# A change to a kernel

A Trainium2 kernel in Tile for eight cores. Each change is traced through the code before it is run; then its result is given, and at the end why.

## The inputs

From the reference program:

~~~python
D_MODEL = 1024
BATCH = 1
SEQ = 1024
DEPTH = 2
D_MIX = D_MODEL
DN_HEADS = 4
DN_HEAD_DIM = 128
DN_WIDTH = DN_HEADS * DN_HEAD_DIM
DN_CONV = 4
CHUNK = 64
SC_WIDTH = D_MIX - DN_WIDTH
SC_GROUPS = 4
SC_GROUP_DIM = SC_WIDTH // SC_GROUPS
SC_CONV = 3
D_FF = ((8 * D_MODEL + 3 * 256 - 1) // (3 * 256)) * 256
W_IN_COLS = 4 * DN_WIDTH + 2 * DN_HEADS + 3 * SC_WIDTH
EPS = 1e-6
kernel_name = 'hybrid_gdn_shortconv_swiglu'
_drawn_inputs = setup_float32
def setup_float32(seed: int = 0) -> dict:
    key = jax.random.key(0)
    ks = jax.random.split(key, 16)
    f32 = jnp.float32
    def nrm(k, shape, scale):
        return jax.random.normal(k, shape, f32) * scale
    def gain(k, shape):
        return 1.0 + 0.02 * jax.random.normal(k, shape, f32)
    x = nrm(ks[0], (BATCH, SEQ, D_MODEL), 1.0)
    norm1_g = gain(ks[1], (DEPTH, D_MODEL))
    w_in = nrm(ks[2], (DEPTH, D_MODEL, W_IN_COLS), D_MODEL ** -0.5)
    dn_conv_w = nrm(ks[3], (DEPTH, DN_CONV, 3 * DN_WIDTH), DN_CONV ** -0.5)
    dn_a_log = jnp.log(jax.random.uniform(ks[4], (DEPTH, DN_HEADS), f32, 1.0, 16.0))
    dt = jnp.exp(jax.random.uniform(ks[5], (DEPTH, DN_HEADS), f32, math.log(1e-3), math.log(1e-1)))
    dn_dt_bias = dt + jnp.log(-jnp.expm1(-dt))
    dn_norm_g = gain(ks[6], (DEPTH, DN_HEAD_DIM))
    sc_conv_w = nrm(ks[7], (DEPTH, SC_CONV, SC_WIDTH), SC_CONV ** -0.5)
    sc_norm_g = gain(ks[8], (DEPTH, SC_WIDTH))
    w_out = nrm(ks[9], (DEPTH, D_MIX, D_MODEL), D_MIX ** -0.5)
    norm2_g = gain(ks[10], (DEPTH, D_MODEL))
    ffn_w_gate = nrm(ks[11], (DEPTH, D_MODEL, D_FF), D_MODEL ** -0.5)
    ffn_w_up = nrm(ks[12], (DEPTH, D_MODEL, D_FF), D_MODEL ** -0.5)
    ffn_w_down = nrm(ks[13], (DEPTH, D_FF, D_MODEL), D_FF ** -0.5)
    final_norm_g = gain(ks[14], (D_MODEL,))
    return {'x': x, 'norm1_g': norm1_g, 'w_in': w_in, 'dn_conv_w': dn_conv_w,
            'dn_a_log': dn_a_log, 'dn_dt_bias': dn_dt_bias, 'dn_norm_g': dn_norm_g,
            'sc_conv_w': sc_conv_w, 'sc_norm_g': sc_norm_g, 'w_out': w_out,
            'norm2_g': norm2_g, 'ffn_w_gate': ffn_w_gate, 'ffn_w_up': ffn_w_up,
            'ffn_w_down': ffn_w_down, 'final_norm_g': final_norm_g}
def setup_float32(seed=0):
    import zlib
    import numpy as np
    out = dict(_drawn_inputs(seed))
    spreads = {}
    factors = {'dn_norm_g': 5.197, 'sc_norm_g': 3.296, 'norm2_g': 3.07, 'final_norm_g': 2.871}
    for name, (base, spread) in spreads.items():
        noise = np.random.default_rng([zlib.crc32(name.encode()), seed]).standard_normal(out[name].shape)
        drawn = base * np.exp(spread * noise) if base else spread * noise
        out[name] = __import__('jax').numpy.asarray(drawn.astype(out[name].dtype))
    for name, factor in factors.items():
        out[name] = (out[name] * factor).astype(out[name].dtype)
    return out
def setup_inputs():
    return {k: jnp.asarray(v).astype(jnp.bfloat16) for k, v in setup_float32(0).items()}
~~~

## The kernel

This version passes the check below. Parts that the changes do not touch are left out, as marked.

~~~python
import contextlib
import math
import concourse.bass as bass
from concourse import mybir
from concourse.libnrt import PhysicalAddress, get_dma_mask_from_physical, logical_to_physical_core_id
G8 = [list(range(8))]
AF = mybir.ActivationFunctionType
ALU = mybir.AluOpType
F32 = mybir.dt.float32
BF = mybir.dt.bfloat16
EPS = 1e-6
ET = mybir.EngineType
def input_shard_spec():
    h4 = ("core_a", "core_b")
    a8 = ("core_a", "core_b", "hbm")
    return {
        "dn_a_log": (None, h4),
        "dn_dt_bias": (None, h4),
        "sc_conv_w": (None, None, h4),
        "sc_norm_g": (None, h4),
        "ffn_w_gate": (None, None, a8),
        "ffn_w_up": (None, None, a8),
        "ffn_w_down": (None, a8, None),
    }
T_K, T_Q, T_V, T_Z, T_GC, T_HV, T_GB = range(7)
FT = [(0, 128), (128, 128), (256, 96)]
def kernel(tc, ins, outs):
# ... lines 28 to 42 left out
    ):
        order.enter_context(tc.manual_schedule(engines={ET.PE, ET.Activation, ET.DVE, ET.Pool, ET.SP}))
        def ps(dtype=F32, cols=512, name="ps"):
            return pp.tile([128, cols], dtype, tag="ps", name=name)
        c_one = cp.tile([128, 1], F32, name="c_one")
        dve.memset(c_one[:], 1.0)
        warm = cp.tile([128, 1], F32, name="warm")
        act.activation(warm[:], c_one[:], AF.Exp)
        x_bf = wp.tile([128, 1024], BF, name="x_bf", tag="xbf")
        parn = [cp.tile([128, 128], BF, name=f"parn{i}") for i in range(2)]
        dve.memset(parn[0][:], 0.0)
        dve.memset(parn[1][:], 0.0)
        par = cp.tile([128, 128], BF, name="par")
# ... lines 56 to 61 left out
        hs = cp.tile([128, 4], BF, name="hs")
        def load_params():
            h_pl = nc.gpsimd.partition_id() // 2
            pool.dma_start(out=par[0:24, :], in_=ins["dn_conv_w"][:, :, :].rearrange("l t (j w) -> (l t j) w", j=3)[:, bass.ds(h_pl * 128, 128)])
            pool.dma_start(out=par[24:30, :], in_=ins["sc_conv_w"][:, :, :].rearrange("l t c -> (l t) c"))
            pool.dma_start(out=par[30:32, :], in_=ins["dn_norm_g"][:, :])
            pool.dma_start(out=par[32:34, :], in_=ins["sc_norm_g"][:, :])
            pool.dma_start(out=hs[:, 0:2], in_=ins["dn_a_log"][:, :].flatten().unsqueeze(0).to_broadcast([128, 2]))
            pool.dma_start(out=hs[:, 2:4], in_=ins["dn_dt_bias"][:, :].flatten().unsqueeze(0).to_broadcast([128, 2]))
            pool.dma_start(out=parn[1][16:32, :], in_=ins["norm2_g"][:, :].rearrange("l (k c) -> (l k) c", c=128))
            pool.dma_start(out=parn[1][32:40, :], in_=ins["final_norm_g"][:].rearrange("(k c) -> k c", c=128))
        offs = {T_K: 512, T_Q: 0, T_V: 1024, T_Z: 1536, T_GB: 2056, T_GC: 2568, T_HV: 3080}
        wab8 = [cp.tile([128, 8, 8], BF, name=f"wab8_{l}") for l in range(2)]
        def load_wab(l):
            nc.sync.dma_start(out=wab8[l][:], in_=ins["w_in"][l, :, 2048:2056].rearrange("(k p) c -> p k c", p=128))
        load_wab(0)
        def hold(t, src):
            if src is not None:
                nc.sync.dma_start(out=t, in_=src)
        def load_win(l, t, lo, hi):
            for i in range(lo, hi):
                nc.sync.dma_start(
                    out=t[:, :, i, :],
                    in_=ins["w_in"][l, :, bass.ds(h_sp * 128 + offs[i], 128)].rearrange("(k p) c -> p k c", p=128),
                )
        def win_tile(l):
            return cp.tile([128, 8, 7, 128], BF, name=f"win_{l}", tag="win")
        win = win_tile(0)
        load_win(0, win, 0, 3)
        def load_wout(l, after):
            t = cp.tile([128, 8, 1024], BF, name=f"wout_{l}", tag="wout")
            hold(t[0:1, 0, 0:1], after)
            nc.sync.dma_start(out=t[:], in_=ins["w_out"][l].rearrange("(k p) c -> p k c", p=128))
            return t
        def load_wgu(l, after):
            r = []
            for nm in ("gate", "up"):
                t = cp.tile([128, 8, 352], BF, name=f"w{nm}_{l}", tag="w" + nm)
                hold(t[0:1, 0, 0:1], after)
                nc.sync.dma_start(out=t[:], in_=ins["ffn_w_" + nm][l].rearrange("(k p) c -> p k c", p=128))
                r.append(t)
            return r
        def load_wd(l, after):
            t = cp.tile([128, 3, 1024], BF, name=f"wd_{l}", tag="wd")
            for m, (o, n) in enumerate(FT):
                hold(t[0:1, m, 0:1], after)
                nc.sync.dma_start(out=t[0:n, m, :], in_=ins["ffn_w_down"][l, o : o + n, :])
            return t
        def tri(name, op, base, cm, step, fill, on, dtype):
            t = cp.tile([128, 128], dtype, name=name)
            pool.memset(t[:], on)
            pool.affine_select(out=t[:], in_=t[:], pattern=[[step, 128]], compare_op=op, fill=fill,
                               base=base, channel_multiplier=cm)
            return t
        ident = tri("ident", ALU.is_equal, 0, 1, -1, 0.0, 1.0, BF)
        load_params()
        wab0 = [cp.tile([128, 8, 128], BF, name=f"wab_{l}") for l in range(2)]
        ones = cp.tile([128, 128], BF, name="ones")
        dve.memset(ones[:], 1.0)
        onesm = cp.tile([128, 128], BF, name="onesm")
        dve.memset(onesm[:], 1.0 / 128)
        onese = cp.tile([128, 128], BF, name="onese")
        dve.memset(onese[:], EPS * 128)
        onef = cp.tile([128, 128], F32, name="onef")
        dve.memset(onef[:], 1.0)
        mhalf = cp.tile([128, 4], F32, name="mhalf")
        dve.memset(mhalf[:], -0.5)
        c_eps = cp.tile([128, 1], F32, name="c_eps")
        dve.memset(c_eps[:], EPS)
        c_oeps = cp.tile([128, 1], F32, name="c_oeps")
        dve.memset(c_oeps[:], EPS * 128 * EPS)
        par8 = cp.tile([128, 4, 2], F32, name="par8")
        dve.memset(par8[:, :, 0:1], 1.0)
        dve.memset(par8[:, :, 1:2], 0.0)
        first_half = cp.tile([128, 1], F32, name="first_half")
        dve.tensor_copy(first_half[:], par8[:].rearrange("p a b -> p (a b)")[:, bass.ds(pid_v, 1)])
        identF = cp.tile([128, 128], F32, name="identF")
        dve.tensor_copy(identF[:], ident[:])
        def per_g(shape, name):
            return [cp.tile(shape, BF, name=f"{name}{g}") for g in range(2)]
# ... lines 142 to 145 left out
        ysend = [cp.tile([128, 8, 8, 64], BF, name="ysend")] * 2
        yrecv = [cp.tile([128, 8, 8, 64], BF, name="yrecv")] * 2
        s_all = []
        for l in range(2):
            s_all.append(cp.tile([128, 9, 128], BF, name=f"s_all{l}"))
        osend = cp.tile([128, 2, 8, 64], BF, name="osend")
        orecv = cp.tile([128, 2, 8, 64], BF, name="orecv")
        for g in range(2):
            pool.memset(own8[g][:, :, :, 0:3], 0.0)
        def norm_sq(g):
            sq = rp.tile([128, 512], BF, name="sq", tag="sq")
            act.activation(sq[:], x[:, g].rearrange("p k t -> p (k t)"), AF.Square)
            return sq
        def norm_gain(g, col):
            xg = rp.tile([128, 8, 64], F32, name="xg", tag="xg")
            pool.tensor_tensor(xg[:], x[:, g], ncol[:, col : col + 8].unsqueeze(2).to_broadcast([128, 8, 64]), ALU.mult)
            return xg
        def norm_rows(sq):
            p = ps(cols=8, name="msc")
            for k in range(8):
                pe.matmul(p[0:64, 0:1], sq[:, 64 * k : 64 * k + 64], ones[:, 0:1], start=(k == 0), stop=(k == 7))
            m = rp.tile([64, 1], F32, name="ms", tag="ms")
            dve.tensor_scalar(m[:], p[0:64, 0:1], 1.0 / 1024, EPS, ALU.mult, ALU.add)
            return m
        def norm_dg(m):
            r = rp.tile([64, 1], F32, name="rstd", tag="rstd")
            pool.tensor_tensor(r[:], m[:], mhalf[0:64, 0:1], ALU.pow)
            dg = rp.tile([64, 64], F32, name="dg", tag="dg")
            dve.tensor_scalar_mul(dg[:], identF[0:64, 0:64], r[:])
            return dg
        def norm_bc(dg):
            rb = ps(cols=64, name="rb")
            pe.matmul(rb[:], onef[0:64, :], dg[:], start=True, stop=True)
            return rb[:]
        def norm_lnexp(sq):
            p = ps(cols=64, name="msb")
            for k in range(8):
                pe.matmul(p[:], ones[:], sq[:, 64 * k : 64 * k + 64], start=(k == 0), stop=(k == 7))
            r = rp.tile([128, 64], F32, name="nrs", tag="nrs")
            act.activation(r[:], p[:], AF.Abs_reciprocal_sqrt, scale=1.0 / 1024, bias=c_eps[:])
            return r[:]
        def bck(rb, lo, hi, n=8):
            return rb[:, lo:hi].unsqueeze(1).to_broadcast([128, n, hi - lo])
        def cpy(p, o, i):
            if p == 0:
                dve.tensor_copy(o, i)
            else:
                act.activation(o, i, AF.Copy)
        def prep_mix(g, xg, rb):
            ov = own8[g][:].rearrange("p (h s) k c -> p s h k c", s=2)
            for s in range(2):
                dve.tensor_tensor(ov[:, s, 0, :, 3:35], xg[:, :, 32 * s : 32 * s + 32], bck(rb, 32 * s, 32 * s + 32), ALU.mult)
            if g == 1:
                dve.tensor_copy(ov[:, 1, 0, :, 0:3], ov[:, 0, 0, :, 32:35])
            for hh in range(1, 4):
                cpy(hh == 2, own8[g][:, 2 * hh : 2 * hh + 2], own8[g][:, 0:2])
        def a2a(cc, sem, dst, src, pat):
            inc = cc.remote_dma_broadcast_einops(dst, src, remote_sem=cc.sems[sem], rearrange=pat)
            cc.wait_inc(cc.sems[sem], inc, acquire=[dst])
        def send_own(cc, sem, g):
            a2a(cc, sem, hT1[g][:], own8[g][:], "R p S k f -> S p R k f")
        def send_mix(g, xg, rb):
            prep_mix(g, xg, rb)
            with tc.collective(replica_groups=G8, shared_outs=[hT1[g][:]], sems=1) as cc:
                send_own(cc, 0, g)
        for l in range(2):
            dve.memset(wab0[l][:], 0.0)
        x = cp.tile([128, 2, 8, 64], F32, name="x")
        sq_t = wp.tile([128, 1024], BF, name="sq_t", tag="lg")
        ss = wp.tile([128, 1], F32, name="ss")
        act.activation(sq_t[:], x_bf[:], AF.Square, accum_out=ss[:])
        pcol = cp.tile([128, 34], F32, name="pcol")
        ncol = cp.tile([128, 40], F32, name="ncol")
        for i in range(2):
# ... lines 220 to 223 left out
            dve.tensor_copy(x[:, 0, 4 * i : 4 * i + 4, :], pv[:, :, 0, :])
            act.activation(x[:, 1, 4 * i : 4 * i + 4, :], pv[:, :, 1, :], AF.Copy)
        parT_ps = ps(BF, 128, "parT_ps")
        pe.transpose(parT_ps[:], parn[0][:], ident[:])
# ... lines 228 to 230 left out
        dg0 = wp.tile([128, 128], F32, name="dg0")
# ... lines 232 to 247 left out
        def make_wab(l):
            t = wab0[l]
            for j in range(2):
                dve.tensor_copy(t[:, :, j : j + 1], wab8[l][:, :, bass.ds(h_v + 4 * j, 1)])
            wab.append(t)
        def make_diag(l):
            t = cp.tile([128, 15, 128], BF, name=f"diag_{l}")
            for j in range(15):
                col = 12 * l + 3 * (j % 4) + (1, 0, 2)[j // 4] if j < 12 else 24 + 3 * l + j - 12
                dve.tensor_scalar(t[:, j, :], ident[:], pcol[:, col : col + 1], 0.5 if j < 12 else 1.0, ALU.mult, ALU.mult)
            diag.append(t)
# ... lines 259 to 263 left out
        hsf = cp.tile([128, 4], F32, name="hsf")
        dve.tensor_copy(hsf[:], hs[:])
        nega = cp.tile([128, 2], F32, name="nega")
        act.activation(nega[:], hsf[:, 0:2], AF.Exp)
        dve.tensor_scalar_mul(nega[:], nega[:], -1.0)
        halfg = cp.tile([128, 2], F32, name="halfg")
# ... lines 270 to 276 left out
        bdm = cp.tile([128, 128], BF, name="bdm")
# ... lines 278 to 282 left out
        obm = cp.tile([128, 128], BF, name="obm")
        dve.tensor_tensor(obm[:], SLb[:], bdm[:], ALU.subtract)
        def cs(c):
            return slice(128 * c, 128 * c + 128)
        def bcm(t, n):
            return t[:].unsqueeze(1).to_broadcast([128, n, 128])
        def c4(ap, n=4):
            return ap.rearrange("p (a b) -> p a b", a=n)
        class Mixer:
            def __init__(self, l, W):
                self.l, self.W = l, W
                self.bufs = {i: wp.tile([128, 515], BF, name=f"pb{i}", tag=f"pb{i}") for i in (T_K, T_Q, T_V, T_GC)}
                self.cv = wp.tile([128, 515], BF, name="cv", tag="cv")
                self.gbt = wp.tile([128, 512], BF, name="gbt", tag="gbt")
                self.zs = wp.tile([128, 512], BF, name="zs", tag="zs")
                self.abrow = [wp.tile([128, 256], F32, name=f"abrow{g}", tag=f"dargT_{g}") for g in range(2)]
                self.so = {i: [wp.tile([128, 256], BF, name=f"so{i}_{p}", tag=f"so{i}_{p}") for p in range(2)] for i in (T_K, T_Q, T_V)}
                self.yb = [wp.tile([128, 256], BF, name=f"yb{p}", tag=f"yb{p}") for p in range(2)]
                self.p = {}
            def mm(self, i, g, k0=0, k1=8):
                if k0 == 0:
                    self.p[i] = ps(name=f"proj{i}")
                p = self.p[i]
                for k in range(k0, k1):
                    lhs = wab[self.l][:, k, :] if i == 9 else self.W[:, k, i, :]
                    pe.matmul(p[:, 0:256].rearrange("p (r t) -> p r t", r=8), lhs, hT1[g][:, :, k, 3:35],
                              start=(k == 0), stop=(k == 7))
            def halos(self, tiles):
                self.h = ps(cols=32, name="halo")
                for n, i in enumerate(tiles):
                    for k in range(8):
                        pe.matmul(self.h[:, 4 * n : 4 * n + 3], self.W[:, k, i, :], hT1[1][:, 7, k, 0:3], start=(k == 0), stop=(k == 7))
                bufs = self.bufs
                for n, i in enumerate(tiles):
                    if i in bufs:
                        dve.tensor_copy(bufs[i][:, 0:3], self.h[:, 4 * n : 4 * n + 3])
                    else:
                        dve.tensor_tensor(self.cv[:, 0:3], self.h[:, 4 * n : 4 * n + 3], bufs[T_GC][:, 0:3], ALU.mult)
            def evac(self, i, g):
                bufs, p = self.bufs, self.p[i]
                sl = slice(256 * g, 256 * g + 256)
                bl = slice(3 + 256 * g, 259 + 256 * g)
                if i in (T_K, T_V):
                    dve.tensor_copy(bufs[i][:, bl], p[:, 0:256])
                elif i in (T_Q, T_GC):
                    act.activation(bufs[i][:, bl], p[:, 0:256], AF.Copy)
                elif i == T_HV:
                    dve.tensor_tensor(self.cv[:, bl], p[:, 0:256], bufs[T_GC][:, bl], ALU.mult)
                elif i == T_GB:
                    act.activation(self.gbt[:, sl], p[:, 0:256], AF.Copy)
                elif i == T_Z:
                    zt = rp.tile([128, 256], F32, name="zt", tag="zt")
                    act.activation(zt[:], p[:, 0:256], AF.Tanh, scale=0.5)
                    dve.scalar_tensor_tensor(self.zs[:, sl], zt[:], 1.0, p[:, 0:256], ALU.add, ALU.mult)
                elif i == 9:
                    cpy(g, self.abrow[g][:], p[:, 0:256])
            def proj(self, i, g):
                self.mm(i, g)
                self.evac(i, g)
            def conv(self, buf, off, taps, d0, p, lo, hi):
                c = ps(cols=256, name="conv")
                for j in range(taps):
                    b = off + j + 256 * p
                    pe.matmul(c[:, lo:hi], diag[self.l][:, d0 + j, :], buf[:, b + lo : b + hi], start=(j == 0), stop=(j == taps - 1))
                return c
            def silu(self, i, p, lo=0, hi=256):
                d0 = {T_K: 0, T_Q: 4, T_V: 8}[i]
                c = self.conv(self.bufs[i], 0, 4, d0, p, lo, hi)
                th = rp.tile([128, 256], F32, name="th", tag="th")
                act.activation(th[:, lo:hi], c[:, lo:hi], AF.Tanh)
                dve.scalar_tensor_tensor(self.so[i][p][:, lo:hi], th[:, lo:hi], 1.0, c[:, lo:hi], ALU.add, ALU.mult)
            def silu3(self, i):
                d0 = {T_K: 0, T_Q: 4, T_V: 8}[i]
                c = self.conv(self.bufs[i], 0, 4, d0, 0, 0, 3)
                m = rp.tile([128, 3], F32, name="m3", tag="m3")
                dve.tensor_scalar_max(m[:], c[:, 0:3], -40.0)
                act.activation(m[:], m[:], AF.Exp, scale=-2.0)
                act.activation(m[:], m[:], AF.Ln, bias=c_one[:])
                act.activation(m[:], m[:], AF.Exp, scale=-1.0)
                dve.scalar_tensor_tensor(self.so[i][0][:, 0:3], c[:, 0:3], 2.0, m[:], ALU.mult, ALU.mult)
            def short(self, p, lo=0, hi=256):
                c = self.conv(self.cv, 1, 3, 12, p, lo, hi)
                dve.tensor_tensor(self.yb[p][:, lo:hi], c[:, lo:hi], self.gbt[:, 256 * p + lo : 256 * p + hi], ALU.mult)
        def keep_warm(n):
            if n == 0:
                return
            p = ps(name="warmp")
            for i in range(n):
                pe.matmul(p[:], ident[:], diag[0][:, 0:4, :].rearrange("p a b -> p (a b)"), start=True, stop=True)
        order.close()
        order.enter_context(tc.manual_schedule(engines={ET.PE, ET.Activation, ET.DVE, ET.SP}))
        class Scal:
            def __init__(self, l, p):
                self.l, self.p = l, p
                def t(nm, n=2):
                    return wp.tile([128, n], F32, name=f"{nm}_{p}", tag=f"{nm}_{p}")
                self.av, self.aab, self.ae, self.g = t("av"), t("aab"), t("ae"), t("g")
                self.bcl, self.beta, self.rk2, self.rk, self.sV, self.sK, self.sA = (
                    t("bcl"), t("beta"), t("rk2"), t("rk"), t("sV"), t("sK"), t("sA"))
                self.cum, self.ecol, self.ssk = t("cum"), t("ecol", 6), t("ssk")
                def m(nm, dt=BF):
                    return wp.tile([128, 256], dt, name=f"{nm}_{p}", tag=f"{nm}_{p}")
                self.Dec, self.DecT, self.ecum = m("Dec"), m("DecT"), m("ecum")
                self.darg, self.dargT, self.cumr = m("darg", F32), m("dargT", F32), m("cumr", F32)
            def cols(self, abrow):
                self.abp = ps(cols=4, name="abp")
                for c in range(2):
                    pe.matmul(self.abp[:, 2 * c : 2 * c + 2], abrow[:, cs(c)], identF[:, 0:2], start=True, stop=True)
            def logs(self):
                a2 = self.abp[:].rearrange("p (a b) -> p a b", b=2)
                l = self.l
                dve.tensor_scalar_add(self.av[:], a2[:, :, 1], hsf[:, 2 + l : 3 + l])
                dve.scalar_tensor_tensor(self.aab[:], self.av[:], -1.0, self.av[:], ALU.mult, ALU.min)
                dve.tensor_scalar_max(self.bcl[:], a2[:, :, 0], -80.0)
                act.activation(self.ae[:], self.aab[:], AF.Exp)
                act.activation(self.ae[:], self.ae[:], AF.Ln, bias=c_one[:])
                act.activation(self.bcl[:], self.bcl[:], AF.Exp, scale=-1.0)
            def logs2(self):
                l = self.l
                dve.scalar_tensor_tensor(self.g[:], self.av[:], 0.0, self.ae[:], ALU.max, ALU.add)
                dve.tensor_scalar_mul(self.g[:], self.g[:], nega[:, l : l + 1])
                dve.tensor_scalar_add(self.bcl[:], self.bcl[:], 1.0)
                dve.reciprocal(self.beta[:], self.bcl[:])
            def cums(self):
                self.cps = ps(cols=8, name="cps")
                g = self.g
                pe.matmul(self.cps[:, 0:2], Uf[:], g[:], start=True, stop=True)
                pe.matmul(self.cps[:, 2:4], onef[:], g[:], start=True, stop=True)
                pe.matmul(self.cps[:, 4:6], SLf[:], g[:], start=True, stop=True)
                self.cump = ps(cols=256, name="cump")
                for c in range(2):
                    pe.matmul(self.cump[:, cs(c)], g[:, c : c + 1].to_broadcast([128, 128]), Uf[:], start=True, stop=True)
                dve.tensor_copy(self.cum[:], self.cps[:, 0:2])
                for c in range(2):
                    dve.tensor_scalar(self.darg[:, cs(c)], self.cump[:, cs(c)], self.cum[:, c : c + 1], 0.0, ALU.subtract, ALU.max)
            def decays(self):
                act.activation(self.ecol[:], self.cps[:, 0:6], AF.Exp)
                act.activation(self.Dec[:], self.darg[:], AF.Exp, scale=-1.0)
                act.activation(self.cumr[:], self.cump[:], AF.Copy)
            def decays2(self):
                for c in range(2):
                    pool.tensor_scalar(self.dargT[:, cs(c)], self.cumr[:, cs(c)], self.cum[:, c : c + 1], 0.0, ALU.subtract, ALU.min)
            def decays3(self):
                act.activation(self.ecum[:], self.cumr[:], AF.Exp)
                act.activation(self.DecT[:], self.dargT[:], AF.Exp)
                pool.affine_select(out=c4(self.DecT[:], 2), in_=c4(self.DecT[:], 2), pattern=[[0, 2], [1, 128]], compare_op=ALU.is_ge,
                                   fill=0.0, base=0, channel_multiplier=-1)
            def knorm(self, cks):
                dve.tensor_scalar_add(self.ssk[:], cks, EPS)
                dve.reciprocal(self.rk2[:], self.ssk[:])
                dve.scalar_tensor_tensor(self.sA[:], self.beta[:], -1.0, self.rk2[:], ALU.mult, ALU.mult)
                pool.tensor_tensor(self.rk[:], self.ssk[:], mhalf[:, 0:2], ALU.pow)
            def knorm2(self):
                dve.tensor_tensor(self.sK[:], self.sA[:], self.ecol[:, 0:2], ALU.mult)
                dve.tensor_tensor(self.sV[:], self.beta[:], self.rk[:], ALU.mult)
        def pr(p):
            return slice(256 * p, 256 * p + 256)
        def g0_steps(l, m):
            sc = Scal(l, 0)
            def s0():
                m.proj(9, 0)
            def s1():
                m.proj(T_K, 0)
            def s2():
                m.mm(T_Q, 0)
            def s3():
                m.mm(T_V, 0)
            def s4():
                m.evac(T_Q, 0)
                m.evac(T_V, 0)
                m.silu(T_K, 0, 3, 256)
                sc.cols(m.abrow[0])
                m.proj(T_Z, 0)
                m.silu(T_Q, 0, 3, 256)
                m.silu(T_V, 0, 3, 256)
                act.preload_act_table_set("natural_log_exp_and_others")
                sc.logs()
                sc.logs2()
                m.proj(T_GC, 0)
                sc.cums()
                m.proj(T_HV, 0)
                sc.decays()
                m.proj(T_GB, 0)
                m.short(0, 2, 256)
                sc.decays2()
                sc.decays3()
            return sc, [s0, s1, s2, s3, s4]
        mx = Mixer(0, win)
        sc0, steps = g0_steps(0, mx)
        for f in steps:
            f()
        for l in range(2):
            proj, mm, evac = mx.proj, mx.mm, mx.evac
            sc1 = Scal(l, 1)
            scs = [sc0, sc1]
            kT, qT, vT = mx.so[T_K], mx.so[T_Q], mx.so[T_V]
            def two(name, shape=(128, 256), tag=None):
                return [wp.tile(list(shape), BF, name=f"{name}{p}", tag=f"{tag or name}{p}") for p in range(2)]
            At, ksq, Adt, Aot, Ad, ktok, Kd = two("At"), two("ksq"), two("Adt"), two("Aot"), two("Ad"), two("ktok"), two("Kd")
            Rr = two("Rr", (128, 2, 256))
            qsq, qdec, qkT = two("qsq"), two("qdec"), two("qkT")
            Gp, Xs, Xps, Ps, Pts = ([None, None] for _ in range(5))
            MMs, Mts, M2s, Rs, R1p = ([None, None] for _ in range(5))
            def tok(col):
                return col.unsqueeze(2).to_broadcast([128, 2, 128])
            def gram(p):
                act.activation(ksq[p][:], kT[p][:], AF.Square)
                Gp[p] = ps(cols=264, name="Gp")
                for c in range(2):
                    pe.matmul(Gp[p][:, cs(c)], kT[p][:, cs(c)], kT[p][:, cs(c)], start=(c == 0), stop=(c == 1))
                for c in range(2):
                    pe.matmul(Gp[p][:, 256 + c : 257 + c], ksq[p][:, cs(c)], ones[:, 0:1], start=(c == 0), stop=(c == 1))
            def adt(p):
                scs[p].knorm(Gp[p][:, 256:258])
                for c in range(2):
                    dve.scalar_tensor_tensor(At[p][:, cs(c)], Gp[p][:, cs(c)], scs[p].sA[:, c : c + 1], scs[p].Dec[:, cs(c)], ALU.mult, ALU.mult)
                dve.tensor_tensor(c4(Adt[p][:], 2), c4(At[p][:], 2), bcm(bdm, 2), ALU.mult)
                pool.tensor_tensor(c4(Aot[p][:], 2), c4(At[p][:], 2), bcm(obm, 2), ALU.mult)
            def solve_start(p):
                Ap = ps(BF, 256, "Ap")
                for c in range(2):
                    pe.transpose(Ap[:, cs(c)], Adt[p][:, cs(c)], ident[:])
                act.activation(Ad[p][:], Ap[:], AF.Copy)
                X = rp.tile([128, 256], BF, name="X", tag=f"X{p}")
                dve.tensor_tensor(c4(X[:], 2), c4(Ap[:], 2), bcm(ident, 2), ALU.add)
                Xs[p] = X
                Ps[p], Pts[p] = Ad[p][:], Adt[p][:]
            def solve_x0(p):
                Xps[p] = ps(cols=256, name="Xp")
                pe.matmul(Xps[p][:], ident[:], Xs[p][:], start=True, stop=True)
            nxtP = [None, None]
            def level(p, lev):
                Ptp = ps(cols=512 if p == 0 else 256, name="Ptp")
                last = lev == 3
                for c in range(2):
                    pe.matmul(Ptp[:, cs(c)], Ps[p][:, cs(c)], Pts[p][:, cs(c)], start=(c == 0), stop=(c == 1 and (last or p == 1)))
                PP = rp.tile([128, 512], BF, name="PP", tag=f"PP{p}")
                if p == 0:
                    if not last:
                        for c in range(2):
                            pe.matmul(Ptp[:, cs(2 + c)], Pts[p][:, cs(c)], Ps[p][:, cs(c)], start=False, stop=(c == 1))
                    w = 256 if last else 512
                    act.activation(PP[:, 0:w], Ptp[:, 0:w], AF.Copy)
                else:
                    act.activation(PP[:, 0:256], Ptp[:], AF.Copy)
                    if not last:
                        Pp = ps(cols=256, name="Pp")
                        for c in range(2):
                            pe.matmul(Pp[:, cs(c)], Pts[p][:, cs(c)], Ps[p][:, cs(c)], start=(c == 0), stop=(c == 1))
                        dve.tensor_copy(PP[:, 256:512], Pp[:])
                nxtP[p] = PP
            def xstep(p):
                PP = nxtP[p]
                Pts[p], Ps[p] = PP[:, 0:256], PP[:, 256:512]
                for c in range(2):
                    pe.matmul(Xps[p][:, cs(c)], Pts[p][:, cs(c)], Xs[p][:, cs(c)], start=False, stop=(c == 1), skip_group_check=True)
                X = rp.tile([128, 256], BF, name="X", tag=f"X{p}")
                cpy(p, X[:], Xps[p][:])
                Xs[p] = X
            def blocks(p):
# ... lines 543 to 547 left out
                M = wp.tile([128, 256], BF, name="M", tag=f"M{p}")
                Mt = wp.tile([128, 256], BF, name="Mt", tag=f"Mt{p}")
                act.activation(Mt[:], Mtp[:], AF.Copy)
                dve.tensor_copy(M[:], Mp[:])
                MMs[p], Mts[p] = M, Mt
# ... lines 553 to 556 left out
            def evR(p):
                Rs[p] = [rp.tile([128, 256], BF, name="R", tag=f"R{p}{c}") for c in range(2)]
                for c in range(2):
                    cpy(c, Rs[p][c][:], R1p[p][c][:])
            def rstep(p, mats):
                for c in range(2):
                    pe.matmul(R1p[p][c][:], mats[p][:, cs(c)], Rs[p][c][:], start=False, stop=True, skip_group_check=True)
                evR(p)
            def square(p):
                M2p = ps(cols=256, name="M2p")
                for c in range(2):
                    pe.matmul(M2p[:, cs(c)], Mts[p][:, cs(c)], MMs[p][:, cs(c)], start=(c == 0), stop=(c == 1))
                M2s[p] = wp.tile([128, 256], BF, name="M2", tag=f"M2{p}")
                cpy(1, M2s[p][:], M2p[:])
            def ktrans(p):
                kp = ps(BF, 256, "kp")
                for c in range(2):
                    pe.transpose(kp[:, cs(c)], kT[p][:, cs(c)], ident[:])
                act.activation(ktok[p][:], kp[:], AF.Copy)
                dve.tensor_tensor(scs[p].sK[:], scs[p].sA[:], scs[p].ecol[:, 0:2], ALU.mult)
                pool.tensor_tensor(Rr[p][:, :, 128:256], c4(ktok[p][:], 2), tok(scs[p].sK[:]), ALU.mult)
                pool.tensor_tensor(c4(Kd[p][:], 2), c4(ktok[p][:], 2), tok(scs[p].ecol[:, 4:6]), ALU.mult)
            def vtrans(p):
                vp = ps(BF, 256, "vp")
                for c in range(2):
                    pe.transpose(vp[:, cs(c)], vT[p][:, cs(c)], ident[:])
                dve.tensor_tensor(scs[p].sV[:], scs[p].beta[:], scs[p].rk[:], ALU.mult)
                dve.tensor_tensor(Rr[p][:, :, 0:128], c4(vp[:], 2), tok(scs[p].sV[:]), ALU.mult)
            def qk(p):
                QKp = ps(cols=256, name="QKp")
                for c in range(2):
                    pe.matmul(QKp[:, cs(c)], kT[p][:, cs(c)], qT[p][:, cs(c)], start=(c == 0), stop=(c == 1))
                dve.tensor_tensor(qkT[p][:], QKp[:], scs[p].DecT[:], ALU.mult)
                pool.tensor_tensor(qdec[p][:], qT[p][:], scs[p].ecum[:], ALU.mult)
                pool.tensor_tensor(qsq[p][:], qT[p][:], qT[p][:], ALU.mult)
            def half(i, lo):
                mm(i, 1, lo, lo + 4)
                if lo:
                    evac(i, 1)
            units = [lambda: half(T_V, 0), lambda: half(T_V, 4), lambda: half(T_Z, 0), lambda: half(T_Z, 4),
                     lambda: mx.silu(T_V, 1), lambda: vtrans(1), lambda: half(T_Q, 0), lambda: half(T_Q, 4),
                     lambda: mx.silu(T_Q, 1), lambda: half(T_GC, 0), lambda: half(T_GC, 4), lambda: half(T_HV, 0), lambda: half(T_HV, 4),
                     lambda: half(T_GB, 0), lambda: half(T_GB, 4)]
            def fill(n=1):
                for _ in range(n):
                    units.pop(0)()
            xch = contextlib.ExitStack()
            cc = xch.enter_context(tc.collective(
                replica_groups=G8, shared_outs=[s_all[l][:, 1:9, :], orecv[:], hTF[0][:], hTF[1][:]], sems=8))
            mx.halos([T_K])
            mm(9, 1, 0, 4)
            mx.silu3(T_K)
            mm(9, 1, 4, 8)
            evac(9, 1)
            mm(T_K, 1, 0, 4)
            gram(0)
            sc1.cols(mx.abrow[1])
            mm(T_K, 1, 4, 8)
            sc1.logs()
            evac(T_K, 1)
            sc1.logs2()
            adt(0)
            mx.halos([T_Q, T_V, T_GC, T_HV])
            sc1.cums()
            mx.silu(T_K, 1)
            solve_start(0)
            act.activation(sc1.ecol[:], sc1.cps[:, 0:6], AF.Exp)
            act.activation(sc1.Dec[:], sc1.darg[:], AF.Exp, scale=-1.0)
            fill()
            solve_x0(0)
            gram(1)
            level(0, 0)
            adt(1)
            fill()
            ktrans(0)
            xstep(0)
            solve_start(1)
            act.activation(sc1.cumr[:], sc1.cump[:], AF.Copy)
            level(0, 1)
            solve_x0(1)
            fill()
            xstep(0)
            sc1.decays2()
            level(1, 0)
            level(0, 2)
            mx.silu(T_V, 0, 0, 3)
            fill()
            xstep(1)
            xstep(0)
            ktrans(1)
            level(1, 1)
            level(0, 3)
            vtrans(0)
            fill()
            xstep(1)
            xstep(0)
            level(1, 2)
            blocks(0)
            sc1.decays3()
            fill()
            xstep(1)
            level(1, 3)
            square(0)
            rstep(0, MMs)
            fill()
            xstep(1)
            mx.silu(T_Q, 0, 0, 3)
            rstep(0, M2s)
            blocks(1)
            fill()
            Mn = wp.tile([128, 512], BF, name="Mn", tag="Mn")
            Qt = two("Qt")
            QP = wp.tile([128, 4, 256], BF, name="QP", tag="actT1")
            def u(c):
                return Rs[c // 2][c % 2][:, 0:128]
            def w_(c):
                return Rs[c // 2][c % 2][:, 128:256]
            def trans(p):
                Mnp = ps(cols=256, name="Mnp")
                for c in range(2):
                    pe.matmul(Mnp[:, cs(c)], w_(2 * p + c), Kd[p][:, cs(c)], start=(c == 0), stop=(c == 1))
                for c in range(2):
                    dve.scalar_tensor_tensor(Mn[:, cs(2 * p + c)], ident[:], scs[p].ecol[:, 2 + c : 3 + c], Mnp[:, cs(c)], ALU.mult, ALU.add)
            def state(n):
# ... lines 681 to 689 left out
                if n < 3:
                    act.activation(QP[:, n + 1, :], st[:], AF.Copy)
                return st
            trans(0)
            square(1)
            rstep(1, MMs)
            fill()
            state(0)
            qk(0)
            rstep(1, M2s)
            fill()
            state(1)
            trans(1)
            fill()
            state(2)
            qk(1)
            fill()
            st = state(3)
            S4 = wp.tile([128, 128], BF, name="S4", tag="S4")
            act.activation(S4[:], st[:], AF.Copy, scale=first_half[:])
            inc = cc.remote_dma_broadcast_einops(s_all[l][:, 1:9, :], S4[:], remote_sem=cc.sems[0], repeat="R p f -> S p R f")
            cc.wait_inc(cc.sems[0], inc, acquire=[s_all[l][:, 1:9, :]])
            act.preload_act_table_set("abs_reciprocal_sqrt_and_small")
            ysq = two("ysq", tag="Ad")
            Qtp = [None, None]
            op = [None, None]
            for p in range(2):
                Qtp[p] = ps(cols=256, name="Qtp")
                for c in range(2):
                    pe.matmul(Qtp[p][:, cs(c)], w_(2 * p + c), qkT[p][:, cs(c)], start=(c == 0), stop=(c == 1))
                dve.tensor_tensor(Qt[p][:], Qtp[p][:], qdec[p][:], ALU.add)
                fill()
            PQ = two("PQ", tag="ktok")
            op = [ps(cols=256, name="op") for p in range(2)]
            PQp = [ps(cols=256, name="PQp") for p in range(2)]
            for c in range(1, 4):
                pe.matmul(PQp[c // 2][:, cs(c % 2)], QP[:, c, 128:256], Qt[c // 2][:, cs(c % 2)], start=(c != 3), stop=(c != 2))
            dve.tensor_copy(PQ[0][:, 128:256], PQp[0][:, 128:256])
            dve.tensor_copy(PQ[1][:], PQp[1][:])
            fill()
            for p in range(2):
                for c in range(2):
                    pe.matmul(op[p][:, cs(c)], u(2 * p + c), qkT[p][:, cs(c)], start=(c == 0), stop=False)
            for c in range(1, 4):
                pe.matmul(op[c // 2][:, cs(c % 2)], QP[:, c, 0:128], Qt[c // 2][:, cs(c % 2)], start=False, stop=False)
            mx.short(0, 0, 2)
            act.activation(ysq[0][:], mx.yb[0][:], AF.Square)
            msy, msp = ps(name="msy"), [ps(cols=256, name="msp") for g in range(2)]
            for p in range(2):
                pe.matmul(msp[p][:], onese[:], qsq[p][:], start=True, stop=False)
            Ssel = wp.tile([128, 1, 128], BF, name="Ssel", tag="Ssel")
            dve.tensor_copy(Ssel[:], s_all[l][:, bass.ds(pid_v, 1), :])
            osq, rs, oz = two("osq", tag="ksq"), two("rs", tag="Adt"), two("oz", tag="Aot")
            pe.matmul(op[0][:, 0:128], Ssel[:, 0, :], Qt[0][:, 0:128], start=False, stop=False)
            pe.matmul(op[0][:, 128:256], Ssel[:, 0, :], PQ[0][:, 128:256], start=False, stop=True)
            pe.matmul(op[1][:], Ssel[:, 0, :], PQ[1][:], start=False, stop=True)
            mx.short(1)
            def grt(ap):
                return ap.rearrange("p (r t) -> p r t", r=8)
            for p in range(2):
                act.activation(osq[p][:], op[p][:], AF.Square)
                pe.matmul(msp[p][:], onesm[:], osq[p][:], start=False, stop=True)
                dve.scalar_tensor_tensor(oz[p][:], op[p][:], halfg[:, l : l + 1], mx.zs[:, pr(p)], ALU.mult, ALU.mult)
            act.activation(ysq[1][:], mx.yb[1][:], AF.Square)
            for p in range(2):
                pe.matmul(msy[:, pr(p)], onesm[:], ysq[p][:], start=(p == 0), stop=(p == 1))
            rsy = wp.tile([128, 512], BF, name="rsy", tag="rsy")
# ... lines 757 to 761 left out
            for g in range(2):
                act.activation(rsy[:, pr(g)], msy[:, pr(g)], AF.Abs_reciprocal_sqrt, bias=c_eps[:])
                gs = slice(32 * g, 32 * g + 32)
                dve.scalar_tensor_tensor(osend[:, 1, :, gs], grt(mx.yb[g][:]), pcol[:, 32 + l : 33 + l], grt(rsy[:, pr(g)]), ALU.mult, ALU.mult)
                a2a(cc, 2 + g, orecv[:, 1, :, gs], osend[:, 1, :, gs], "R p S f -> S p R f")
            wp_ps = [ps(name="wop0"), ps(name="wop1")]
            wo = [t[:].rearrange("p (k g s t) -> p k g s t", k=4, g=2, s=2) for t in wp_ps]
            def wout_mm(gi, gs):
                for hh in range(4):
                    rv = orecv[:, gi].rearrange("p (h s) (g t) -> p h g s t", s=2, g=2)[:, hh, gs]
                    for k in range(8):
                        pe.matmul(wo[k // 4][:, k % 4, gs], wout[:, 4 * gi + hh, cs(k)], rv,
                                  start=(gi == 0 and hh == 0 and k % 4 == 0), stop=(gi == 1 and gs.stop == 2 and hh == 3 and k % 4 == 3), skip_group_check=True)
            keep_warm(7)
            wout_mm(0, slice(0, 2))
            for g in range(2):
                wout_mm(1, slice(g, g + 1))
                keep_warm(2)
                sq = rp.tile([128, 512], BF, name="sq", tag="sq")
# ... lines 781 to 784 left out
                xg = rp.tile([128, 8, 64], F32, name="xg", tag="xg")
# ... lines 786 to 801 left out
            actT = [wp.tile([128, 3, 512], BF, name=f"actT{g}", tag=f"actT{g}") for g in range(2)]
            def gu_mm(g, m, wt, p, k0=0, k1=8):
                o, cnt = FT[m]
                for k in range(k0, k1):
                    pe.matmul(p[0:cnt, :].rearrange("p (r t) -> p r t", r=8), wt[:, k, o : o + cnt],
                              hTF[g][:, :, k, :], start=(k == 0), stop=(k == 7))
            def gu_act(g, m, gp, up):
                o, cnt = FT[m]
                sg = rp.tile([128, 512], BF, name="sg", tag="sg")
                act.activation(sg[0:cnt, :], gp[0:cnt, :], AF.Silu)
                dve.tensor_tensor(actT[g][0:cnt, m, :], up[0:cnt, :], sg[0:cnt, :], ALU.mult)
            def down(g, k0, k1):
                for k in range(k0, k1):
                    p = ps(name="dp")
                    for m, (o, cnt) in enumerate(FT):
                        pe.matmul(p[:], wd[0:cnt, m, cs(k)], actT[g][0:cnt, m, :], start=(m == 0), stop=(m == 2))
                    cpy(k % 2, ysend[g][:, :, k, :], p[:].rearrange("p (r t) -> p r t", r=8))
            def y_send(cc, sem, g, k0, k1):
                a2a(cc, sem, yrecv[g][:, :, k0:k1, :], ysend[g][:, :, k0:k1, :], "R p S k f -> S p R k f")
            def halves(t):
                return t[:].rearrange("p r k t -> p r (k t)").rearrange("p r (s k t) -> p r s k t", s=2, k=8)
            def down_half(s):
                yv = halves(ysend[1])
                for kp in range(4):
                    p = ps(name="dp")
                    for j in range(2):
                        for m, (o, cnt) in enumerate(FT):
                            av = actT[1][0:cnt, m, :].rearrange("p (r s t) -> p r s t", r=8, s=2)[:, :, s, :]
                            pe.matmul(p[:, pr(j)].rearrange("p (r t) -> p r t", r=8), wd[0:cnt, m, cs(2 * kp + j)], av,
                                      start=(j == 0 and m == 0), stop=(j == 1 and m == 2))
                    cpy(kp % 2, yv[:, :, s, 2 * kp : 2 * kp + 2, :], p[:].rearrange("p (j r t) -> p r j t", j=2, r=8))
            def y_send_half(cc, sem, s):
                n = slice(256 * s, 256 * s + 256)
                a2a(cc, sem, yrecv[1][:].rearrange("p r k t -> p r (k t)")[:, :, n], ysend[1][:].rearrange("p r k t -> p r (k t)")[:, :, n], "R p S f -> S p R f")
            def fold(g, k0, k1):
                n = 64 * (k1 - k0)
                p = ps(cols=n, name="yp")
                for r in range(8):
                    pe.matmul(p[:], ident[:], yrecv[g][:, r, k0:k1, :].rearrange("p k t -> p (k t)"), start=(r == 0), stop=(r == 7))
                xs = x[:, g, k0:k1, :].rearrange("p k t -> p (k t)")
                dve.tensor_tensor(xs, xs, p[:], ALU.add)
# ... lines 843 to 858 left out
            if l == 1:
                fo = wp.tile([128, 8, 64], BF, name="fo")
                fin = cp.tile([128, 8, 1024], BF, name="fin", tag="wout")
                fr = wp.tile([128, 1], F32, name="fr")
                rows = [slice(0, 64), slice(64, 96), slice(96, 128)]
                held = wp.tile([1, 1], BF, name="held")
            def to_tokens(rows, xt, sq):
                n = rows.stop - rows.start
                ms, p = ps(cols=8, name="fms"), [ps(BF, 512, "fT") for i in range(2)]
                for k in range(8):
                    pe.matmul(ms[rows, 0:1], sq[:, n * k : n * k + n], ones[:, 0:1], start=(k == 0), stop=(k == 7))
                for k in range(8):
                    pe.transpose(p[k // 4][rows, cs(k % 4)], xt[:, k, :], ident[:])
                return p, ms
            def normalize(rows, p, ms):
                if rows.start == 0:
                    dve.tensor_scalar(fr[rows], ms[rows, 0:1], 1.0 / 1024, EPS, ALU.mult, ALU.add)
                    pool.tensor_tensor(fr[rows], fr[rows], mhalf[rows, 0:1], ALU.pow)
                else:
                    act.activation(fr[rows], ms[rows, 0:1], AF.Abs_reciprocal_sqrt, scale=1.0 / 1024, bias=c_eps[rows])
                dve.tensor_scalar_mul(fin[rows, 0, 0:512], p[0][rows], fr[rows])
                act.activation(fin[rows, 0, 512:1024], p[1][rows], AF.Copy, scale=fr[rows])
            def write(q):
                g, s = q // 2, q % 2
                nc.sync.dma_start(
                    out=out[0, 512 * s + 256 * g : 512 * s + 256 * g + 256, :].rearrange("(r t) d -> t r d", t=32),
                    in_=fin[32 * q : 32 * q + 32],
                )
# ... lines 887 to 899 left out
            def write1():
                nc.sync.dma_start(out=held[:], in_=yrecv[1][0:1, 7, 7, 63:64])
                write(1)
            order.close()
            order.enter_context(tc.manual_schedule(engines={ET.PE, ET.Activation, ET.DVE, ET.Pool, ET.SP}))
            for m in range(3):
# ... lines 906 to 914 left out
                if m == 1:
                    sq = rp.tile([128, 512], BF, name="sq", tag="sq")
# ... lines 917 to 926 left out
            def step(n=1):
                for _ in range(min(n, len(nxt))):
                    nxt.pop(0)()
            ypc = [yrecv[1][:, :, 0:4, :], yrecv[1][:, :, 4:6, :], yrecv[1][:, :, 6:8, :]]
            if l == 0:
                dg = norm_dg(ms0)
                with tc.collective(replica_groups=G8, shared_outs=[hT1[0][:], hT1[1][:], *ypc], sems=5) as cc:
# ... lines 934 to 944 left out
                    wd = load_wd(1, load_after)
                    mx = Mixer(1, win)
                    sc0, nxt = g0_steps(1, mx)
                    step(1)
                    sq = rp.tile([128, 512], BF, name="sq", tag="sq")
                    xg1 = rp.tile([128, 8, 64], F32, name="xg", tag="xg")
# ... lines 951 to 965 left out
            else:
                yv = [yrecv[1][:].rearrange("p r k t -> p r (k t)")[:, :, 256 * i : 256 * i + 256] for i in range(2)]
                with tc.collective(replica_groups=G8, shared_outs=[*yv, *[fin[q, 1:8] for q in rows]], sems=5) as cc:
                    normalize(rows[0], *tk0)
                    down_half(0)
                    finish(cc, 0, rows[0], lambda: None)
                    y_send_half(cc, 1, 0)
                    down_half(1)
                    y_send_half(cc, 2, 1)
                    act.preload_act_table_set("abs_reciprocal_sqrt_and_small")
                    for i in range(2):
                        fx = wp.tile([128, 8, 32], BF, name=f"fx{i}")
                        sq = rp.tile([128, 256], BF, name="sq", tag="sq")
# ... lines 979 to 987 left out
                        normalize(rows[1 + i], *to_tokens(rows[1 + i], fx, sq))
                        finish(cc, 3 + i, rows[1 + i], (write1, lambda: None)[i])
~~~

## The check

Each version is built for the chip and then run in the instruction-level simulator with its race detector on. The run must end, and the outputs must be finite and agree with the reference within bounds. A version can fail by a data race, a semaphore race, a deadlock, NaN or inf, wrong values, a read of memory that it has not written, or a refusal by the build. The simulator fills memory that was never written with NaN and refuses most reads of bytes that still belong to an earlier tile. Tile gives a tile its slot at its first write; tiles of one tag take their slots in the order in which the code first writes them, while other ready work may be reordered; a deadlock over slots is found when the kernel is built.

## Change 1, to the kernel above

~~~diff
--- before.py
+++ after.py
@@ -459,13 +459,7 @@
                 sc.logs()
                 sc.logs2()
                 m.proj(T_GC, 0)
-                sc.cums()
                 m.proj(T_HV, 0)
-                sc.decays()
-                m.proj(T_GB, 0)
-                m.short(0, 2, 256)
-                sc.decays2()
-                sc.decays3()
             return sc, [s0, s1, s2, s3, s4]
         mx = Mixer(0, win)
         sc0, steps = g0_steps(0, mx)
@@ -589,12 +583,13 @@
                 dve.tensor_tensor(qkT[p][:], QKp[:], scs[p].DecT[:], ALU.mult)
                 pool.tensor_tensor(qdec[p][:], qT[p][:], scs[p].ecum[:], ALU.mult)
                 pool.tensor_tensor(qsq[p][:], qT[p][:], qT[p][:], ALU.mult)
-            def half(i, lo):
-                mm(i, 1, lo, lo + 4)
+            def half(i, lo, g=1):
+                mm(i, g, lo, lo + 4)
                 if lo:
-                    evac(i, 1)
-            units = [lambda: half(T_V, 0), lambda: half(T_V, 4), lambda: half(T_Z, 0), lambda: half(T_Z, 4),
-                     lambda: mx.silu(T_V, 1), lambda: vtrans(1), lambda: half(T_Q, 0), lambda: half(T_Q, 4),
+                    evac(i, g)
+            units = [lambda: half(T_GB, 0, 0), lambda: half(T_GB, 4, 0), lambda: half(T_V, 0), lambda: half(T_V, 4),
+                     lambda: half(T_Z, 0), lambda: half(T_Z, 4), lambda: mx.silu(T_V, 1), lambda: vtrans(1),
+                     lambda: half(T_Q, 0), lambda: half(T_Q, 4), lambda: mx.short(0),
                      lambda: mx.silu(T_Q, 1), lambda: half(T_GC, 0), lambda: half(T_GC, 4), lambda: half(T_HV, 0), lambda: half(T_HV, 4),
                      lambda: half(T_GB, 0), lambda: half(T_GB, 4)]
             def fill(n=1):
@@ -604,25 +599,28 @@
             cc = xch.enter_context(tc.collective(
                 replica_groups=G8, shared_outs=[s_all[l][:, 1:9, :], orecv[:], hTF[0][:], hTF[1][:]], sems=8))
             mx.halos([T_K])
-            mm(9, 1, 0, 4)
+            mm(9, 1)
             mx.silu3(T_K)
-            mm(9, 1, 4, 8)
             evac(9, 1)
+            sc0.cums()
+            sc0.decays()
             mm(T_K, 1, 0, 4)
             gram(0)
             sc1.cols(mx.abrow[1])
             mm(T_K, 1, 4, 8)
             sc1.logs()
+            adt(0)
             evac(T_K, 1)
             sc1.logs2()
-            adt(0)
-            mx.halos([T_Q, T_V, T_GC, T_HV])
+            sc0.decays2()
+            fill(2)
+            mx.silu(T_K, 1)
             sc1.cums()
-            mx.silu(T_K, 1)
             solve_start(0)
             act.activation(sc1.ecol[:], sc1.cps[:, 0:6], AF.Exp)
             act.activation(sc1.Dec[:], sc1.darg[:], AF.Exp, scale=-1.0)
-            fill()
+            act.activation(sc1.cumr[:], sc1.cump[:], AF.Copy)
+            fill(2)
             solve_x0(0)
             gram(1)
             level(0, 0)
@@ -631,11 +629,12 @@
             ktrans(0)
             xstep(0)
             solve_start(1)
-            act.activation(sc1.cumr[:], sc1.cump[:], AF.Copy)
             level(0, 1)
+            mx.halos([T_Q, T_V, T_GC, T_HV])
             solve_x0(1)
             fill()
             xstep(0)
+            sc0.decays3()
             sc1.decays2()
             level(1, 0)
             level(0, 2)
@@ -726,13 +725,12 @@
                 pe.matmul(PQp[c // 2][:, cs(c % 2)], QP[:, c, 128:256], Qt[c // 2][:, cs(c % 2)], start=(c != 3), stop=(c != 2))
             dve.tensor_copy(PQ[0][:, 128:256], PQp[0][:, 128:256])
             dve.tensor_copy(PQ[1][:], PQp[1][:])
-            fill()
+            fill(len(units))
             for p in range(2):
                 for c in range(2):
                     pe.matmul(op[p][:, cs(c)], u(2 * p + c), qkT[p][:, cs(c)], start=(c == 0), stop=False)
             for c in range(1, 4):
                 pe.matmul(op[c // 2][:, cs(c % 2)], QP[:, c, 0:128], Qt[c // 2][:, cs(c % 2)], start=False, stop=False)
-            mx.short(0, 0, 2)
             act.activation(ysq[0][:], mx.yb[0][:], AF.Square)
             msy, msp = ps(name="msy"), [ps(cols=256, name="msp") for g in range(2)]
             for p in range(2):
~~~

### Trace

1. Hunks in order.
 - `g0_steps` s4: drops `sc.cums`, `sc.decays`, `m.proj(T_GB, 0)`, `m.short(0, 2, 256)`, `sc.decays2`, `sc.decays3`. Buffers: cum_0, darg_0, ecol_0, Dec_0, cumr_0, dargT_0, ecum_0, DecT_0, gbt, yb[0].
 - `half` gains `g`; units gain `half(T_GB, 0, 0)`, `half(T_GB, 4, 0)` and `mx.short(0)`.
 - Loop head: `mm(9, 1)` whole; `sc0.cums()`, `sc0.decays()` before `gram(0)`; `adt(0)` earlier; `sc0.decays2()`; `fill(2)` twice; sc1's cumr copy earlier; halos moved out.
 - Halos now follow `level(0, 1)`; `sc0.decays3()` precedes `sc1.decays2()`.
 - Tail: `fill(len(units))`; `mx.short(0, 0, 2)` dropped.
 All new PSUM tiles use tag ps; no semaphore, shape or SBUF tile is added.

2. Removed block: does every removed call reappear? cums and decays come before `gram(0)`, decays2 after `sc1.logs2()`, decays3 after the third `xstep` position. GB for g 0 is units 1 and 2, and short(0) is unit 11 with lo=0, hi=256, covering both former pieces (2..256 and 0..2). Nothing is lost. In both layers `sc0` comes from `g0_steps`, so the name refers to the current layer's object.

3. Unit count: GB0, GB4, V0, V4, Z0, Z4, siluV, vtrans (8), Q0, Q4, short(0), siluQ (12), GC0, GC4, HV0, HV4, GB0, GB4 (18). Fills: 2 before `mx.silu(T_K, 1)`, 2 before `solve_x0(0)` (4), after adt(1) (5), after solve_x0(1) (6), after silu(T_V,0,0,3) (7), after vtrans(0) (8), after sc1.decays3 (9), after rstep(0,MMs) (10), after blocks(1) (11), after rstep(1,MMs) (12), after rstep(1,M2s) (13), after trans(1) (14), after qk(1) (15), two in the Qtp loop (17), then `fill(len(units))` takes 1. The pop never meets an empty list, and all 18 run.

4. Could a shifted unit come after its consumer? siluV(p=1) is fill 7 and V's evac is fill 4; `vtrans(1)` is fill 8, after `adt(1)` gave sc1.rk and beta, and ahead of `blocks(1)`. siluQ(1) is fill 12, Q's evac fill 10, and `qk(1)` comes after fill 14, so `qT[1]` is written. GC evac (14) precedes HV evac (16), which multiplies by `bufs[T_GC][:, bl]`. GB g1 ends at fill 18, before `mx.short(1)`. Z g1 ends at fill 6, and zs is read only for oz. All producers are earlier in code order, which PE, ACT and DVE follow here.

5. short(0) and halos. Conv with off=1, p=0 reads cv columns 1 to 258. Columns 3 to 258 are from `m.proj(T_HV, 0)` in s4; columns 1 and 2 are from the halo multiply in `dve.tensor_tensor(self.cv[:, 0:3], ...)`, now after level(0,1), before fill 11. That multiply reads `bufs[T_GC][:, 0:3]`, written one trip earlier in the same loop (list order T_Q, T_V, T_GC, T_HV). gbt[0:256] comes from fill 2. ysq[0] reads yb[0] afterwards. Closed.

6. Did anything read the Q or V halos between their old and new places? `mx.silu(T_K, 1)` reads bufs[T_K] from column 256. The V unit run there only evacuates to columns 259 on. First readers are `mx.silu(T_V, 0, 0, 3)` and `mx.silu(T_Q, 0, 0, 3)`, both later. The earlier silus in s4 used lo=3, reading from column 3. T_K's halo remains first, ahead of `silu3`.

7. Scal chain for p=0. `logs2` in s4 writes g; `cums` reads it into cps and cump; DVE writes cum and darg; `decays` writes ecol, Dec, cumr. `adt(0)` reads Dec and beta, later. `ktrans(0)` reads ecol[:,0:2] and [:,4:6], later. decays2 reads cumr and cum on Pool, both SBUF, legal for an engine which the Trainium skill's PSUM page bars from PSUM. decays3 reads dargT and writes DecT and ecum; `qk(0)` reads them much later. Pool is outside the manual order here, but the dependency of affine_select on DecT, and of qk on it, is a tracked tile access.

8. Shared tag: abrow[g] and dargT share `dargT_{g}`. For g 0: evac(9,0) writes abrow[0], `sc.cols` reads it in s4, then decays2 writes dargT_0. For g 1: evac(9,1), `sc1.cols`, then sc1.decays2. First-write order remains abrow then dargT in each tag, and the last reader of the former is earlier than the latter's write. Layer 1's abrow[0] is written after layer 0's decays3. No slot cycle.

9. Does DVE read cps while ACT reads it? cum comes from cps on DVE, ecol on ACT. The Trainium skill's PSUM page says that two engines on one bank and quadrant collide, reads included; Tile serializes same-bank pairs of two engines within a tensor, so these are ordered. The moved sc1.cumr copy reads cump on ACT after darg's DVE read, likewise serialized.

10. PSUM slots. The pool depth is in a left-out line; PSUM has 8 banks, one per tile. Walking live tiles in code order: at sc0.cums, cps and cump, both consumed by decays before projK opens. Then projK, Gp0, abp make 3; adt(0) frees Gp0. GB g0 opens and closes inside one fill(2). sc1.cps and sc1.cump with Ap make 3, and the ACT trio frees the first two before V opens; formerly cump stayed until later. Around `halos`: Xp0, projZ and h, then Xp1: at most 4. New crossing: projQ is open from fill 9 to fill 10, alongside Xp1, R1p[0] (2), and level(1,3)'s Ptp or square's M2p: 6 at most. Formerly projQ was open across blocks(1); now it is closed before. GC0 open over state(1) and trans(1), and HV0 over state(3), replace other open projections in similar places. At the op/PQp stage GB0 is open beside four tiles, exactly as in the previous numbering (unit 14 of 15). blocks and state are partly left out; neither changes, and no added tile is seen to push past 8.

11. Accumulation bits: `mm(i, g, lo, lo + 4)` splits a group with start only at k==0 and stop at k==7; each proj has its own bank, so no other start clears its bits. `self.p[6]` for g 0 is consumed by evac before GB g1 replaces it at fill 17.

12. hT1[0] is now read later, within the open xch collective, whose shared_outs are s_all, orecv and hTF, not hT1. The next remote writes to hT1 belong to the following collective that lists hT1[0] and hT1[1]; the g1 units already read hT1[1] up to the same last fill, and the g0 reads end far before it. Win index 6 is also read earlier than before by no unit: s4 used it sooner. ACT's table switches: tanh in the middle of exp/ln was already there, and the Trainium skill says that loads are inserted before every activation needing one.

13. Weighing: no read precedes its writer, tile order on dargT_0 holds, and 18 units meet 18 pops. The riskiest new access is short(0)'s read of cv columns 1 and 2, closed by the halo write after `level(0, 1)`. Residual doubt is the unseen pool depth and blocks. The forecast is a pass.

Verdict before the run: it passes the check (chance of passing: 88 in 100).

### Result

The version passed the check.

## Why change 1 passed

A near version read memory that it had not written, or went out of bounds:

~~~text
concourse.bass_interp.WorkerFailure: Worker process crashed during simulation: 1 (exit code 1), 2 (exit code 1), 4 (exit code 1), 5 (exit code 1), 6 (exit code 1), 7 (exit code 1), 8 (exit code 1)
Worker 1 raised RuntimeError: Attempt to read data for sbuf tensor gbt_326 (id: 69) accessed memory that's uninitialized
(The other workers' errors are in this exception's `raised`, and on stderr.)
~~~

From that version to this one:

~~~diff
--- before.py
+++ after.py
@@ -614,5 +614,5 @@
             sc1.logs2()
             sc0.decays2()
-            fill()
+            fill(2)
             mx.silu(T_K, 1)
             sc1.cums()
@@ -621,5 +621,5 @@
             act.activation(sc1.Dec[:], sc1.darg[:], AF.Exp, scale=-1.0)
             act.activation(sc1.cumr[:], sc1.cump[:], AF.Copy)
-            fill()
+            fill(2)
             solve_x0(0)
             gram(1)
@@ -726,5 +726,5 @@
             dve.tensor_copy(PQ[0][:, 128:256], PQp[0][:, 128:256])
             dve.tensor_copy(PQ[1][:], PQp[1][:])
-            fill()
+            fill(len(units))
             for p in range(2):
                 for c in range(2):
~~~

The easiest place to break is the unit count. The change moves group 0's GB projection and short conv into `units`, which now holds 18 entries, and each `fill` pops from the front. GB for group 1 stands last, at 17 and 18, and `mx.short(1)` reads `gbt[256:512]` after the final fill.

The passing code pops 2 + 2 at the two `fill(2)` lines, then 13 single pops (the Qtp loop's two included), which makes 17; `fill(len(units))` takes the one left, `half(T_GB, 4)`, whose `evac` writes the second half of `gbt`.

The near version had `fill()` in all three places: 15 pops before the last one, 16 in all. Units 17 and 18 never ran, so nothing wrote that half, and its run stopped on uninitialized `gbt_326`. The reader is likely `mx.short(1)`; the message names the tensor only. The first half was safe there too, since unit 2 precedes unit 11, `mx.short(0)`.

The rule comes from the code and the message: every queued unit must run before its buffer is read. Given the two `fill(2)` lines, the last line pops just one, as `fill()` would.

On a chip. No chip run of this version is shown, and a pass in the simulator leaves that open.

The trace in hindsight. The forecast was right. Step 3 decided it: 18 units, 17 pops before the last fill, one left; step 4 then places GB's end at 18 before `mx.short(1)`.

Step 2 is false in "after the third `xstep` position": `sc0.decays3()` follows the second `xstep(0)`. Step 4 is false in "`adt(1)` gave sc1.rk and beta": `knorm` in `adt` gives rk, while beta comes from `sc1.logs2()`. Step 10 is false in "replace other open projections in similar places": before the change `half(T_GC, 0)` already ran at the fill after `rstep(1, M2s)` and `half(T_HV, 0)` at the fill after `qk(1)`, and since three added units meet three added pops ahead of them, both stay where they were. None of these alters an order that matters.

Step 10 rested on the unseen pool depth and the partly left-out blocks and state; the result settles that the build finds no slot deadlock. Step 7's statement that Pool is outside the manual order holds for layer 0 as printed; how the order is set again for layer 1 is not printed.

To carry over. When work is added to a queue drained by scattered single pops, recount entries against pops and check that the last entries run before the reads of what they write.
